# Expert-weight prefetch in a two-layer mixer and MoE trunk: a tenth unit slot, earlier first loads, and expert loops unrolled on the tensor engine

A Trainium2 kernel in raw Bass, reviewed for correctness before it was run.

## The reference

~~~python
import math
import jax, jax.numpy as jnp
from jax import lax
import numpy as np
D_MODEL = 2048
BATCH = 1
SEQ = 256
DEPTH = 2
CHUNK = 64
D_MIX = D_MODEL
N_MIXERS = 4
GROUP_W = D_MIX // N_MIXERS
LRU_HEADS = 4
LRU_BLOCK = GROUP_W // LRU_HEADS
LRU_CONV = 4
LRU_C = 8.0
SCONV_W = 3
GLA_HEADS = 4
GLA_DK = GROUP_W // (2 * GLA_HEADS)
GLA_DV = GROUP_W // GLA_HEADS
GLA_RANK = 16
GLA_TAU = 16.0
ATT_HEADS = 4
ATT_HD = GROUP_W // ATT_HEADS
ATT_PREV_CHUNKS = 8
ATT_BAND = ATT_PREV_CHUNKS + 1
REL_CLIP = 256
N_GROUPS = 4
EXPERTS_PER_GROUP = 4
N_EXPERTS = N_GROUPS * EXPERTS_PER_GROUP
TOP_K = 2
D_EXPERT = D_MODEL // 4
LN_EPS = 1e-5
RMS_EPS = 1e-6
DN_ALPHA = (2 * DEPTH) ** 0.25
DN_BETA = (8 * DEPTH) ** -0.25
IN_SPLITS = (GROUP_W, GROUP_W,
             GROUP_W, GROUP_W, GROUP_W,
             GLA_HEADS * GLA_DK, GLA_HEADS * GLA_DK, GROUP_W, GROUP_W, GLA_RANK,
             GROUP_W, GROUP_W, GROUP_W)
D_IN = sum(IN_SPLITS)
SPLIT_POINTS = tuple(int(p) for p in np.cumsum(IN_SPLITS)[:-1])
kernel_name = 'hybrid_parallel_mixers_hier_moe_deepnorm'
def layer_norm(x, g, b):
    xf = x.astype(jnp.float32)
    mu = jnp.mean(xf, -1, keepdims=True)
    var = jnp.mean(jnp.square(xf - mu), -1, keepdims=True)
    return ((xf - mu) * lax.rsqrt(var + LN_EPS)).astype(x.dtype) * g + b
def causal_dwconv(x, w):
    k, c = w.shape
    return lax.conv_general_dilated(x, w[:, None, :].astype(x.dtype), window_strides=(1,),
                                    padding=[(k - 1, 0)],
                                    dimension_numbers=('NWC', 'WIO', 'NWC'),
                                    feature_group_count=c)
def rg_lru(u, w_a, b_a, w_x, b_x, lam):
    bn, s, _ = u.shape
    ub = u.reshape(bn, s, LRU_HEADS, LRU_BLOCK)
    r = jax.nn.sigmoid(jnp.einsum('bshi,hij->bshj', ub, w_a).reshape(bn, s, GROUP_W) + b_a)
    i = jax.nn.sigmoid(jnp.einsum('bshi,hij->bshj', ub, w_x).reshape(bn, s, GROUP_W) + b_x)
    log_a = (-LRU_C * r.astype(jnp.float32)) * jax.nn.softplus(-lam.astype(jnp.float32))
    a = jnp.exp(log_a)
    mult = jnp.sqrt(-jnp.expm1(2.0 * log_a))
    bterm = mult * (i * u).astype(jnp.float32)
    def combine(c1, c2):
        a1, b1 = c1
        a2, b2 = c2
        return a1 * a2, a2 * b1 + b2
    _, h = lax.associative_scan(combine, (a, bterm), axis=1)
    return h.astype(u.dtype)
def gla(q, k, v, g, a_lr, w_a2, b_a2, norm_w):
    f32 = jnp.float32
    bn, s, _ = q.shape
    nc = s // CHUNK
    q = q.reshape(bn, nc, CHUNK, GLA_HEADS, GLA_DK).astype(f32) * (GLA_DK ** -0.5)
    k = k.reshape(bn, nc, CHUNK, GLA_HEADS, GLA_DK).astype(f32)
    v = v.reshape(bn, nc, CHUNK, GLA_HEADS, GLA_DV).astype(f32)
    log_alpha = jax.nn.log_sigmoid((a_lr @ w_a2 + b_a2).astype(f32)) / GLA_TAU
    log_alpha = log_alpha.reshape(bn, nc, CHUNK, GLA_HEADS, GLA_DK)
    bcum = jnp.cumsum(log_alpha, axis=2)
    b_last = bcum[:, :, -1]
    q_dec = q * jnp.exp(bcum)
    k_inv = k * jnp.exp(-bcum)
    k_end = k * jnp.exp(b_last[:, :, None] - bcum)
    scores = jnp.einsum('bnthk,bnshk->bnhts', q_dec, k_inv)
    causal = jnp.tril(jnp.ones((CHUNK, CHUNK), dtype=bool))
    scores = jnp.where(causal, scores, 0.0)
    o_intra = jnp.einsum('bnhts,bnshv->bnthv', scores, v)
    chunk_kv = jnp.einsum('bnshk,bnshv->nbhkv', k_end, v)
    decay = jnp.exp(b_last).transpose(1, 0, 2, 3)
    def step(state, inp):
        d, kv = inp
        return state * d[..., None] + kv, state
    s0 = jnp.zeros((bn, GLA_HEADS, GLA_DK, GLA_DV), f32)
    _, prev = lax.scan(step, s0, (decay, chunk_kv))
    o_inter = jnp.einsum('bnthk,nbhkv->bnthv', q_dec, prev)
    o = o_intra + o_inter
    o = o * lax.rsqrt(jnp.mean(o * o, -1, keepdims=True) + RMS_EPS)
    o = o.reshape(bn, s, GROUP_W).astype(g.dtype) * norm_w
    return o * jax.nn.silu(g)
def chunk_local_attention(q, k, v, rel_bias):
    f32 = jnp.float32
    bn, s, _ = q.shape
    nc = s // CHUNK
    q = q.reshape(bn, nc, CHUNK, ATT_HEADS, ATT_HD)
    k = k.reshape(bn, nc, CHUNK, ATT_HEADS, ATT_HD)
    v = v.reshape(bn, nc, CHUNK, ATT_HEADS, ATT_HD)
    pad = ((0, 0), (ATT_PREV_CHUNKS, 0), (0, 0), (0, 0), (0, 0))
    kp = jnp.pad(k, pad)
    vp = jnp.pad(v, pad)
    band_idx = jnp.arange(nc)[:, None] + jnp.arange(ATT_BAND)[None, :]
    kb = kp[:, band_idx].reshape(bn, nc, ATT_BAND * CHUNK, ATT_HEADS, ATT_HD)
    vb = vp[:, band_idx].reshape(bn, nc, ATT_BAND * CHUNK, ATT_HEADS, ATT_HD)
    scores = jnp.einsum('bnqhd,bnkhd->bnhqk', q, kb).astype(f32) * (ATT_HD ** -0.5)
    qpos = jnp.arange(CHUNK)
    kpos = jnp.arange(ATT_BAND * CHUNK) - ATT_PREV_CHUNKS * CHUNK
    rel_idx = jnp.clip(qpos[:, None] - kpos[None, :], -REL_CLIP, REL_CLIP) + REL_CLIP
    bias = rel_bias[:, rel_idx].astype(f32)
    valid = (jnp.arange(nc)[:, None] - ATT_PREV_CHUNKS + jnp.arange(ATT_BAND)[None, :]) >= 0
    valid = jnp.repeat(valid, CHUNK, axis=1)
    scores = jnp.where(valid[None, :, None, None, :], scores + bias, -jnp.inf)
    p = jax.nn.softmax(scores, axis=-1).astype(v.dtype)
    o = jnp.einsum('bnhqk,bnkhd->bnqhd', p, vb)
    return o.reshape(bn, s, GROUP_W)
def hier_moe(x, w_rg, b_rg, w_re, b_re, w_gate, w_up, w_down):
    f32 = jnp.float32
    bn, s, d = x.shape
    xt = x.reshape(-1, d)
    g_prob = jax.nn.softmax((xt @ w_rg).astype(f32) + b_rg.astype(f32), axis=-1)
    g_val, g_idx = lax.top_k(g_prob, 1)
    e_logits = ((xt @ w_re).astype(f32) + b_re.astype(f32)).reshape(-1, N_GROUPS, EXPERTS_PER_GROUP)
    g_onehot = jax.nn.one_hot(g_idx[:, 0], N_GROUPS, dtype=f32)
    e_in_group = jnp.einsum('tg,tge->te', g_onehot, e_logits)
    e_val, e_loc = lax.top_k(e_in_group, TOP_K)
    e_w = jax.nn.softmax(e_val, axis=-1) * g_val
    e_idx = g_idx * EXPERTS_PER_GROUP + e_loc
    combine = jnp.sum(jax.nn.one_hot(e_idx, N_EXPERTS, dtype=f32) * e_w[..., None], axis=1)
    combine = combine.astype(x.dtype)
    out = jnp.zeros_like(xt)
    for e in range(N_EXPERTS):
        h = jax.nn.silu(xt @ w_gate[e]) * (xt @ w_up[e])
        out = out + combine[:, e:e + 1] * (h @ w_down[e])
    return out.reshape(bn, s, d)
def setup_inputs(seed: int = 0) -> dict:
    key = jax.random.key(seed)
    ks = jax.random.split(key, 32)
    f32 = jnp.float32
    L = DEPTH
    def nrm(k, shape, scale):
        return jax.random.normal(k, shape, f32) * scale
    a_c = jax.random.uniform(ks[9], (L, GROUP_W), f32, 0.9, 0.999)
    a_base = a_c ** (1.0 / LRU_C)
    lru_lam = jnp.log(a_base) - jnp.log1p(-a_base)
    return {
        'x': nrm(ks[0], (BATCH, SEQ, D_MODEL), 1.0),
        'ln0_g': 1.0 + nrm(ks[1], (D_MODEL,), 0.02),
        'ln0_b': nrm(ks[2], (D_MODEL,), 0.02),
        'w_in': nrm(ks[3], (L, D_MODEL, D_IN), D_MODEL ** -0.5),
        'conv_a_w': nrm(ks[4], (L, LRU_CONV, GROUP_W), LRU_CONV ** -0.5),
        'conv_a_b': nrm(ks[5], (L, GROUP_W), 0.02),
        'lru_wa': nrm(ks[6], (L, LRU_HEADS, LRU_BLOCK, LRU_BLOCK), LRU_BLOCK ** -0.5),
        'lru_ba': nrm(ks[7], (L, GROUP_W), 0.02),
        'lru_wx': nrm(ks[8], (L, LRU_HEADS, LRU_BLOCK, LRU_BLOCK), LRU_BLOCK ** -0.5),
        'lru_bx': nrm(ks[10], (L, GROUP_W), 0.02),
        'lru_lam': lru_lam,
        'conv_b_w': nrm(ks[11], (L, SCONV_W, GROUP_W), SCONV_W ** -0.5),
        'gla_wa2': nrm(ks[12], (L, GLA_RANK, GLA_HEADS * GLA_DK), GLA_RANK ** -0.5),
        'gla_ba2': nrm(ks[13], (L, GLA_HEADS * GLA_DK), 0.02),
        'gla_norm_w': 1.0 + nrm(ks[14], (L, GROUP_W), 0.02),
        'att_rel_bias': nrm(ks[15], (L, ATT_HEADS, 2 * REL_CLIP + 1), 0.1),
        'w_out': nrm(ks[16], (L, D_MIX, D_MODEL), DN_BETA * D_MIX ** -0.5),
        'ln1_g': 1.0 + nrm(ks[17], (L, D_MODEL), 0.02),
        'ln1_b': nrm(ks[18], (L, D_MODEL), 0.02),
        'w_rg': nrm(ks[19], (L, D_MODEL, N_GROUPS), D_MODEL ** -0.5),
        'b_rg': nrm(ks[20], (L, N_GROUPS), 0.01),
        'w_re': nrm(ks[21], (L, D_MODEL, N_EXPERTS), D_MODEL ** -0.5),
        'b_re': nrm(ks[22], (L, N_EXPERTS), 0.01),
        'w_gate': nrm(ks[23], (L, N_EXPERTS, D_MODEL, D_EXPERT), D_MODEL ** -0.5),
        'w_up': nrm(ks[24], (L, N_EXPERTS, D_MODEL, D_EXPERT), D_MODEL ** -0.5),
        'w_down': nrm(ks[25], (L, N_EXPERTS, D_EXPERT, D_MODEL), DN_BETA * D_EXPERT ** -0.5),
        'ln2_g': 1.0 + nrm(ks[26], (L, D_MODEL), 0.02),
        'ln2_b': nrm(ks[27], (L, D_MODEL), 0.02),
    }
def reference(x, ln0_g, ln0_b, w_in, conv_a_w, conv_a_b, lru_wa, lru_ba, lru_wx, lru_bx, lru_lam,
              conv_b_w, gla_wa2, gla_ba2, gla_norm_w, att_rel_bias, w_out, ln1_g, ln1_b,
              w_rg, b_rg, w_re, b_re, w_gate, w_up, w_down, ln2_g, ln2_b):
    h = layer_norm(x, ln0_g, ln0_b)
    for l in range(DEPTH):
        z = h @ w_in[l]
        (a_x, a_g, b_b, b_c, b_h, c_q, c_k, c_v, c_g, c_a, d_q, d_k, d_v) = jnp.split(z, SPLIT_POINTS, axis=-1)
        u = causal_dwconv(a_x, conv_a_w[l]) + conv_a_b[l]
        y_a = rg_lru(u, lru_wa[l], lru_ba[l], lru_wx[l], lru_bx[l], lru_lam[l]) * jax.nn.gelu(a_g)
        y_b = b_b * causal_dwconv(b_c * b_h, conv_b_w[l])
        y_c = gla(c_q, c_k, c_v, c_g, c_a, gla_wa2[l], gla_ba2[l], gla_norm_w[l])
        y_d = chunk_local_attention(d_q, d_k, d_v, att_rel_bias[l])
        mix = jnp.concatenate([y_a, y_b, y_c, y_d], axis=-1) @ w_out[l]
        h = layer_norm(DN_ALPHA * h + mix, ln1_g[l], ln1_b[l])
        ffn = hier_moe(h, w_rg[l], b_rg[l], w_re[l], b_re[l], w_gate[l], w_up[l], w_down[l])
        h = layer_norm(DN_ALPHA * h + ffn, ln2_g[l], ln2_b[l])
    return h
_drawn_inputs = setup_inputs
def setup_inputs(seed=0):
    import zlib
    import numpy as np
    out = dict(_drawn_inputs(seed))
    spreads = {}
    factors = {'conv_a_b': 3.297,
     'lru_ba': 64.0,
     'lru_bx': 59.693,
     'gla_wa2': 3.016,
     'gla_ba2': 8.0,
     'gla_norm_w': 8.0,
     'att_rel_bias': 8.0,
     'b_rg': 8.0,
     'b_re': 25.691}
    for name, (base, spread) in spreads.items():
        noise = np.random.default_rng([zlib.crc32(name.encode()), seed]).standard_normal(out[name].shape)
        drawn = base * np.exp(spread * noise) if base else spread * noise
        out[name] = __import__('jax').numpy.asarray(drawn.astype(out[name].dtype))
    for name, factor in factors.items():
        out[name] = (out[name] * factor).astype(out[name].dtype)
    return out
~~~

## The kernel before

This version passed the check below.

Parts that the change does not touch are left out, as marked.

~~~python
from contextlib import ExitStack
import itertools
import numpy as np
import concourse.bass as bass
from concourse import mybir
F32 = mybir.dt.float32
F32R = mybir.dt.float32r
I32 = mybir.dt.int32
U32 = mybir.dt.uint32
ALU = mybir.AluOpType
ACT = mybir.ActivationFunctionType
AX = mybir.AxisListType
P = 128
BLK = 32
KB = 256
BIG = 3.0e38
NEG = -1.0e30
W_IN = [("cqk", 2560), ("ax", 0), ("cv", 3072), ("dq", 4112), ("dk", 4624), ("cg", 3584), ("dv", 5136),
        ("ag", 512), ("bc", 1536), ("bh", 2048), ("bb", 1024)]
TOKEN_MAJOR = ("cv", "dv")
C_A = 4096
RANK = 16
MIX_K = (8, 0, 12, 4)
ROWS = {"conv_a_w": (0, 16), "conv_a_b": (16, 4), "lru_ba": (20, 4), "lru_bx": (24, 4), "lru_lam": (28, 4),
        "conv_b_w": (32, 12), "gla_ba2": (44, 2), "gla_norm_w": (46, 4)}
NROWS = 50
class Signal:
    def __init__(self, sem, per_layer):
        self.sem, self.per_layer = sem, per_layer
    def at(self, layer, k):
        return layer * self.per_layer + k
def trunk(nc, x, ln0_g, ln0_b, w_in, conv_a_w, conv_a_b, lru_wa, lru_ba, lru_wx, lru_bx, lru_lam, conv_b_w,
          gla_wa2, gla_ba2, gla_norm_w, att_rel_bias, w_out, ln1_g, ln1_b, w_rg, b_rg, w_re, b_re,
          w_gate, w_up, w_down, ln2_g, ln2_b, out):
    _, T, D = x.shape
    L, E = w_gate.shape[0], w_gate.shape[1]
    F = w_gate.shape[3]
    KD = D // P
    KF = F // P
    NT = T // P
    CH = 64
    HEADS = 4
    G = w_rg.shape[2]
    NR = G + E
    NB_MAX = 2 * T // BLK + E
    N_IN = len(W_IN)
    N_OUT = D // 512
    NQ = 4 * (N_IN + N_OUT)
    UNITS = 6
    AHEAD = 3
    SLOTS = 9
    PER_E = 6
    FIXED = 2
    assert NQ % UNITS == 0 and T == 256 and D == 2048 and F == 512
    ALPHA = float((2 * L) ** 0.25)
    LN_EPS, RMS_EPS = 1e-5, 1e-6
    LRU_C, TAU = 8.0, 16.0
    ctx = ExitStack()
    with ctx:
        def sb(name, shape, dt=F32):
            return ctx.enter_context(nc.sbuf_tensor(name, shape, dt))
        def semaphore(name):
            return ctx.enter_context(nc.semaphore(name))
        def signal(name, per_layer):
            return Signal(semaphore(name), per_layer)
        h = sb("h", [P, NT, D])
        room_at = (nc.sbuf_base + 31) // 32 * 32
        room = sb("room", [P, 184 * KB])
        ring_at, arena_at = room_at, room_at + 96 * 1024
        SLOT_KIB = (64, 80, 112, 0, 16, 128, 32, 48, 96)
        def part(name, shape, at):
            return nc.alloc_sbuf_tensor_at(name, shape, F32R, offset=at)
        def area(kib, words):
            return room[:, (96 + kib) * KB:(96 + kib) * KB + words]
        def unit(kib):
            return area(kib, 1024)
        def late(kib, words):
            return room[:, (64 + kib) * KB:(64 + kib) * KB + words]
        def blocks(ap, n):
            return ap.rearrange("p (b t) -> p b t", b=n)
        hT_hi = part("hT_hi", [P, KD, T], arena_at)
        hT_lo = part("hT_lo", [P, KD, T], arena_at + 16 * 1024)
        w_hi = [part(f"w_hi_{i}", [P, 4, 512], at) for i, at in enumerate(
            (arena_at + 32 * 1024, arena_at + 40 * 1024, ring_at + 48 * 1024, ring_at + 56 * 1024))]
        w_lo = [part(f"w_lo_{i}", [P, 4, 512], ring_at + 8 * 1024 * i) for i in range(UNITS)]
        hT = late(0, KD * T).rearrange("p (k t) -> p k t", k=KD)
        r_u, r_r, r_i, r_t = (late(4 * i, 1024) for i in range(4))
        mixT = late(16, KD * T).rearrange("p (k t) -> p k t", k=KD)
        gb_in = late(16, 2 * D).rearrange("p (m n) -> p m n", m=2)
        c_qk, a_qT, b_c = unit(48), unit(48), unit(48)
        c_aT, c_wa2 = area(52, T), area(53, 256)
        c_wca = area(54, KD * 32).rearrange("p (k r) -> p k r", k=KD)
        c_sq, b_p = unit(52), unit(52)
        a_PT = blocks(area(52, HEADS * 384), HEADS)
# ... lines 95 to 142 left out
        mv = sb("mv", [P, NT, 2])
        rstd = sb("rstd", [P, NT, 2])
        sums, mean_neg, eps_col = sb("sums", [P, NT, 5]), sb("mean_neg", [P, NT]), sb("eps_col", [P, 1])
        nmax, rsum = sb("nmax", [P, 2, HEADS]), sb("rsum", [P, 2, HEADS])
        blast = sb("blast", [P, 8])
        br = sb("br", [P, NR])
        def small(at, shape):
            n = int(np.prod(shape))
# ... lines 151 to 164 left out
        M = small(294, (3, NT, 16))
# ... lines 166 to 170 left out
        table_by = area(54, 512).rearrange("p (r e n) -> p r e n", r=2, e=16)
        t32 = sb("t32", [P, 2, NT, 16])
        hot_2 = sb("hot_2", [P, 2, NT, BLK])
        over = sb("over", [P, 16, T // BLK - 1])
        carry = sb("carry", [P, 1])
        tabi = sb("tabi", [P, 6, 16], I32)
        first_key = sb("first_key", [P, 16])
        ps = ctx.enter_context(nc.psum_tensor("ps", [P, 8, 512], F32))
        def banks(b, n):
            return ps[:, b:b + n, :].rearrange("p b n -> p (b n)")
        def w_raw(i):
            return room[:, i * 2048:i * 2048 + 2048].rearrange("p (k n) -> p k n", k=4)
        def slot_words(u):
            at = SLOT_KIB[u % SLOTS] * KB
            return room[:, at:at + 4096]
        def unit_gu(u):
            return slot_words(u).rearrange("p (m k n) -> p m k n", m=2, k=4)
        def unit_down(u):
            return slot_words(u).rearrange("p (f n) -> p f n", f=2)
        w_loaded = [semaphore(f"w_loaded_{i}") for i in range(UNITS)]
        w_rounded, w_split, w_used = (signal(n, NQ) for n in ("w_rounded", "w_split", "w_used"))
        unit_loaded = [semaphore(f"unit_loaded_{s}") for s in range(SLOTS)]
        x_loaded = [[semaphore(f"x_loaded_{t}{i}") for i in range(2)] for t in range(NT)]
        par_loaded, lnc_loaded, lnc0_loaded = semaphore("par_loaded"), semaphore("lnc_loaded"), semaphore("lnc0_loaded")
        mask_ready = signal("mask_ready", 1)
        small_loaded, bias_loaded = signal("small_loaded", 16 * 5), signal("bias_loaded", 16)
        pads_ready = semaphore("pads_ready")
        router_loaded = signal("router_loaded", 16 * 4)
        lru_loaded = signal("lru_loaded", 16 * 2)
        gb_in_loaded = semaphore("gb_in_loaded")
        gb1_loaded = signal("gb1_loaded", 32)
        stored = semaphore("stored")
        consts = semaphore("consts")
        par_T, par_ready = semaphore("par_T"), semaphore("par_ready")
        sp_in, sp_exp, cs_ready = semaphore("sp_in"), semaphore("sp_exp"), semaphore("cs_ready")
        eps_ready = semaphore("eps_ready")
        sc_last, last_added, std_last = (
            signal("sc_last", 4 * NT), signal("last_added", 4 * NT), signal("std_last", NT))
        var_ready, std_ready = semaphore("var_ready"), semaphore("std_ready")
        xn_ready = [semaphore(f"xn_ready_{t}") for t in range(NT)]
        xnT_done, hT_act, hT_dve = (semaphore(n) for n in ("xnT_done", "hT_act", "hT_dve"))
        h_ready = semaphore("h_ready")
        hT_rounded, hT_split = signal("hT_rounded", 5), signal("hT_split", 5)
        z_evac = signal("z_evac", 2 * (N_IN - 1))
        out_first, res_add = signal("out_first", 1), signal("res_add", 2 * N_OUT)
        att_scores, att_max, att_exp, att_prob = (signal(n, 1) for n in ("att_scores", "att_max", "att_exp", "att_prob"))
# ... lines 217 to 221 left out
        kv_done, state_ready, go_done, sq_ready, ms_done, ms_sqrt, rs_done, gla_done = (
            signal(n, 1) for n in ("kv_done", "state_ready", "go_done", "sq_ready", "ms_done", "ms_sqrt", "rs_done",
                                   "gla_done"))
        u_ready, gates_done, gates_free, at_ready, om_ready, mult_ready, lru_done = (
            signal(n, 1) for n in ("u_ready", "gates_done", "gates_free", "at_ready", "om_ready", "mult_ready",
                                   "lru_done"))
# ... lines 228 to 232 left out
        fold_ready = semaphore("fold_ready")
# ... lines 234 to 236 left out
        weighed_ready, place_done, y_rest = semaphore("weighed_ready"), semaphore("place_done"), semaphore("y_rest")
# ... lines 238 to 240 left out
        hot_ready, xrow_done, xrow_ready, xT_done, xe_ready, gu_done, sg_ready, hm_ready, hmT_done, hmT_ready = (
            semaphore(n) for n in ("hot_ready", "xrow_done", "xrow_ready", "xT_done", "xe_ready", "gu_done",
                                   "sg_ready", "hm_ready", "hmT_done", "hmT_ready"))
        y_done, y_ready, place_ready, sc_done, added = (
            semaphore(n) for n in ("y_done", "y_ready", "place_ready", "sc_done", "added"))
        gu_quarter, y_half = [semaphore(f"gu_quarter_{i}") for i in range(3)], semaphore("y_half")
        block = ctx.enter_context(nc.Block())
        def expert_row(eng, row, e):
            lo, hi = {0: (1, T // BLK), 1: (0, 4096), 2: (0, E - 1), 3: (1, 4096), 4: (E, NB_MAX), 5: (E - 1, 4096)}[row]
            return eng.value_load(tabi[0:1, row, bass.ds(e, 1)], min_val=lo, max_val=hi)
        def bank_order(head):
            return (head % 2) * 2 + head // 2
# ... lines 253 to 263 left out
        def _(eng):
            def load_quarter(l, n):
                s, q = n // 4, n % 4
                if s < N_IN:
                    c0 = W_IN[s][1]
                    src = w_in[l, :, c0:c0 + 512].rearrange("(p k) n -> p k n", k=KD)[:, 4 * q:4 * q + 4, :]
                else:
                    c0, k0 = (s - N_IN) * 512, MIX_K[q]
                    src = w_out[l, :, c0:c0 + 512].rearrange("(k p) n -> p k n", p=P)[:, k0:k0 + 4, :]
                if n >= UNITS:
                    eng.wait_ge(w_used.sem, w_used.at(l, n - UNITS + 1))
                eng.dma_start(w_raw(n % UNITS), src).then_inc(w_loaded[n % UNITS], 16)
            def load_entry(l):
                if l:
                    last_block = expert_row(eng, 3, E - 1)
                    eng.wait_ge(gu_done, last_block)
                for n in range(2):
                    load_quarter(l, n)
                if l:
                    eng.wait_ge(y_done, last_block)
                for n in range(2, UNITS):
                    load_quarter(l, n)
                if l == 0:
                    for v in range(2 * L):
                        for m in range(2):
                            src = ((ln1_g, ln1_b), (ln2_g, ln2_b))[v % 2][m][v // 2]
                            eng.dma_start(lnc[:, v + 1, m, :], src.rearrange("(p k) -> p k", k=KD)).then_inc(lnc_loaded, 16)
                    for m in range(1, L):
                        load_parameters(eng, m)
                eng.wait_ge(pads_ready, l + 1)
                for c in range(4):
                    eng.dma_start(c_wa2[32 * c:32 * c + RANK, :], gla_wa2[l]).then_inc(small_loaded.sem, 16)
                eng.dma_start(c_wca[:, :, 0:RANK], w_in[l, :, C_A:C_A + RANK].rearrange("(p k) n -> p k n", k=KD)
                              ).then_inc(small_loaded.sem, 16)
                load_vectors(*((ln0_g, ln0_b) if l == 0 else (ln2_g[l - 1], ln2_b[l - 1])))
            def load_vectors(g, b):
                for m, v in enumerate((g, b)):
                    eng.dma_start(gb_in[:, m, :], v.rearrange("(o n) -> o n", o=1).to_broadcast([P, D])
                                  ).then_inc(gb_in_loaded, 16)
            for t in range(NT):
                for i in range(2):
                    eng.dma_start(h[:, t, 1024 * i:1024 * i + 1024], x[0, t * P:t * P + P, 1024 * i:1024 * i + 1024]
                                  ).then_inc(x_loaded[t][i], 16)
            load_entry(0)
            for l in range(L):
                for m, w in enumerate((lru_wa, lru_wx)):
                    eng.dma_start(r_w[:, m, :, :], w[l].rearrange("h i j -> i h j")).then_inc(lru_loaded.sem, 16)
                for n in range(UNITS, 18):
                    load_quarter(l, n)
                eng.wait_ge(gsc_done.sem, gsc_done.at(l, 1))
                rb = att_rel_bias[l]
                src = bass.AP(tensor=rb.tensor, offset=rb.offset + P + 1,
                              ap=[[1, P], [att_rel_bias.shape[2], HEADS], [1, T]])
                eng.dma_start(blocks(a_H, HEADS), src).then_inc(bias_loaded.sem, 16)
                for n in range(18, 40):
                    load_quarter(l, n)
                eng.wait_ge(att_pT.sem, att_pT.at(l, 1))
                eng.dma_start(wr[:, :, 0:G], w_rg[l].rearrange("(p k) g -> p k g", k=KD)).then_inc(router_loaded.sem, 16)
                eng.dma_start(wr[:, :, G:NR], w_re[l].rearrange("(p k) g -> p k g", k=KD)).then_inc(router_loaded.sem, 16)
                eng.dma_start(br[:, 0:G], b_rg[l:l + 1].to_broadcast([P, G])).then_inc(router_loaded.sem, 16)
                eng.dma_start(br[:, G:NR], b_re[l:l + 1].to_broadcast([P, E])).then_inc(router_loaded.sem, 16)
                for n in range(40, NQ):
                    load_quarter(l, n)
                eng.wait_ge(mix_split.sem, mix_split.at(l, 4))
                def weights(w, e):
                    if e < FIXED:
                        return w[l, e]
                    return w.rearrange("l e a b -> (l e) a b")[bass.ds(l * E + number, 1)].rearrange("o a b -> (o a) b")
                for u in range(PER_E * E):
                    e, i = u // PER_E, u % PER_E
                    if u == SLOTS:
                        eng.wait_ge(rows_zero.sem, rows_zero.at(l, 1))
                        eng.dma_start(gain_1, ln1_g[l:l + 1].to_broadcast([P, D])).then_inc(gb1_loaded.sem, 16)
                        eng.dma_start(shift_rows[0:P:BLK, :], ln1_b[l].rearrange("(c n) -> c n", c=4)).then_inc(gb1_loaded.sem, 16)
                    if e == FIXED and i == 0:
                        eng.wait_ge(tab_ready.sem, tab_ready.at(l, 1))
                    if e >= FIXED and i == 0:
                        number = expert_row(eng, 2, e)
                    if u >= SLOTS:
                        if u == SLOTS:
                            eng.wait_ge(tab_first.sem, tab_first.at(l, 1))
                        if u == SLOTS or (u - SLOTS) % PER_E == 0:
                            last_block = expert_row(eng, 3, (u - SLOTS) // PER_E)
                        eng.wait_ge((*gu_quarter, gu_done, y_half, y_done)[(u - SLOTS) % PER_E], last_block)
                    elif u == 2:
                        eng.wait_ge(w_used.sem, w_used.at(l, 4 * N_IN))
                    elif u == 3:
                        eng.wait_ge(w_used.sem, w_used.at(l, NQ - 4))
                    elif u == 4:
                        eng.wait_ge(w_used.sem, w_used.at(l, NQ - 2))
                    elif u == 6:
                        eng.wait_ge(w_used.sem, w_used.at(l, NQ))
                    if i < 4:
                        for m, w in enumerate((w_gate, w_up)):
                            src = weights(w, e).rearrange("(p k) n -> p k n", k=KD)
                            eng.dma_start(unit_gu(u)[:, m], src[:, 4 * i:4 * i + 4, :]).then_inc(unit_loaded[u % SLOTS], 16)
                    else:
                        src = weights(w_down, e).rearrange("(k p) n -> p k n", p=P)
                        for f in range(2):
                            eng.dma_start(unit_down(u)[:, f, :], src[:, 2 * (i - 4) + f, :]
                                          ).then_inc(unit_loaded[u % SLOTS], 16)
                if l + 1 < L:
                    load_entry(l + 1)
                else:
                    eng.wait_ge(y_done, expert_row(eng, 3, E - 1))
                    load_vectors(ln2_g[l], ln2_b[l])
            eng.wait_ge(h_ready, NT * L + 1)
            eng.dma_start(out[0, 0:P, :], h[:, 0, :]).then_inc(stored, 16)
            for i in range(2):
                sl = slice(i * D // 2, (i + 1) * D // 2)
                eng.wait_ge(h_ready, NT * L + 2 + i)
                eng.dma_start(out[0, P:T, sl], h[:, 1, sl]).then_inc(stored, 16)
            eng.wait_ge(stored, 16 * 3)
# ... lines 377 to 379 left out
        def _(eng):
# ... lines 381 to 414 left out
            for l in range(L):
# ... lines 416 to 419 left out
                eng.wait_ge(gb_in_loaded, 32 * (l + 1))
                eng.wait_ge(w_used.sem, w_used.at(l, 21))
                affine(gb_in)
                if l + 1 < L:
# ... lines 424 to 427 left out
        def _(eng):
            def round_w(l, n):
                if n >= 4:
                    eng.wait_ge(w_used.sem, w_used.at(l, n - 3))
                eng.wait_ge(w_loaded[n % UNITS], 16 * (l * (NQ // UNITS) + n // UNITS + 1))
                eng.activation(w_hi[n % 4][:], w_raw(n % UNITS), ACT.Copy).then_inc(w_rounded.sem, 1)
            def root(n, t):
# ... lines 435 to 466 left out
            for m, v in enumerate((ln0_g, ln0_b)):
                eng.dma_start(lnc[:, 0, m, :], v.rearrange("(p k) -> p k", k=KD)).then_inc(lnc0_loaded, 16)
            load_parameters(eng, 0)
            eng.drain().then_inc(added, 16)
# ... lines 471 to 475 left out
            for l in range(L):
# ... lines 477 to 479 left out
                def evacuate(s, dst, func=ACT.Copy, scale=1.0):
                    b = 2 * (s % 2)
                    eng.wait_ge(w_used.sem, w_used.at(l, 4 * s + 4))
                    for i in range(2):
                        eng.activation(dst[:, i * 512:i * 512 + 512], ps[:, b + i, :], func, scale=scale
# ... lines 485 to 573 left out
                rounds(39, 41)
                eng.wait_ge(lru_done.sem, lru_done.at(l, 1))
                round_mix(0)
                rounds(41, 43)
                evacuate(9, b_h)
                rounds(43, 47)
                eng.wait_ge(w_used.sem, w_used.at(l, 4 * N_IN))
                round_mix(12)
                eng.wait_ge(mixb_ready.sem, mixb_ready.at(l, 2))
# ... lines 583 to 609 left out
                copy_of(first_gathered.sem, first_gathered.at(l, 1), xrow, 3, first_rows.sem)
                eng.wait_ge(tab_first.sem, tab_first.at(l, 1))
                g0, nb = expert_row(eng, 1, 0), expert_row(eng, 4, 0)
                with eng.Fori(0, nb) as j:
                    g = g0 + j
                    eng.wait_ge(gu_done, g + 1)
                    eng.activation(sgate, ps[:, 0, 0:P], ACT.Silu).then_inc(sg_ready, 1)
                    copy_of(xrow_done, g + 1, xrow, 3, xrow_ready)
# ... lines 618 to 621 left out
                    eng.drain()
                    eng.wait_ge(y_done, g + 1)
                    eng.activation(y_hi[:], ps[:, 2, :], ACT.Identity, scale=slot_weight).then_inc(y_ready, 1)
                eng.activation(sums[:, 0, 4:5], eps_col[:], ACT.Sqrt)
# ... lines 626 to 640 left out
        def _(eng):
# ... lines 642 to 665 left out
            for l in range(L):
                def project(s, first, end, between=None):
                    name, b = W_IN[s][0], 2 * (s % 2)
                    if first == 0 and s >= 2:
                        eng.wait_ge(z_evac.sem, z_evac.at(l, 2 * (s - 2) + 2))
                    for q in range(first, end):
# ... lines 672 to 674 left out
                        for ks, o in itertools.product(parts, range(2 if name in TOKEN_MAJOR else 4)):
                            if s == 0 and o == 0:
                                eng.wait_ge(hT_split.sem, hT_split.at(l, q + 2 if q else ks[0] // 2 + 1))
                            for k in ks:
                                kk = 4 * q + k
# ... lines 680 to 689 left out
                            if between and (q, o) in between:
                                between[q, o]()
                        last.then_inc(w_used.sem, 1)
                project(0, 0, 4)
                if l == 0:
# ... lines 695 to 821 left out
                for c in range(N_OUT):
                    s = N_IN + c
                    b = 2 * (s % 2)
                    if c == 0:
                        eng.wait_ge(z_evac.sem, z_evac.at(l, 2 * (N_IN - 1)))
                    elif c >= 2:
                        eng.wait_ge(res_add.sem, res_add.at(l, 2 * (c - 2) + 2))
# ... lines 829 to 838 left out
                    if c < N_OUT - 1:
                        for q in range(4):
                            if c == 0:
                                eng.wait_ge(mix_split.sem, mix_split.at(l, q + 1))
                            elif c == 1 and q == 0:
                                eng.wait_ge(mixb_ready.sem, mixb_ready.at(l, 2))
                            half(q, 0)
                            half(q, 1).then_inc(w_used.sem, 1)
                    else:
                        for q in range(4):
                            last = half(q, 0)
                        last.then_inc(out_first.sem, 1)
                        for q in range(4):
                            if q == 3:
                                turn_half(0)
                            half(q, 1).then_inc(w_used.sem, 1)
                    if c == 1:
                        eng.wait_ge(wr_ready.sem, wr_ready.at(l, 1))
# ... lines 857 to 865 left out
                eng.matmul(ps[:, 1, 32:48], ones[:], M[:, 2, 0, :], start=False, stop=False)
                eng.matmul(ps[:, 1, 32:48], ones[:], M[:, 2, 1, :], start=False, stop=True).then_inc(ranks_done.sem, 1)
                keep_busy(4, 7)
                def gather(ready, count, done):
# ... lines 870 to 882 left out
                def scatter_rows(bank, c, t):
                    r0 = BLK * c
                    for i, y in enumerate((y_hi, y_lo)):
                        last = eng.matmul(ps[:, bank, :], place[r0:r0 + BLK, t * P:t * P + P], y[r0:r0 + BLK, :],
                                          start=(i == 0), stop=(i == 1), tile_position=(r0, 0))
# ... lines 888 to 897 left out
                    eng.wait_ge(weighed_ready, g + 1)
                    for t in range(NT):
                        for c in range(4):
                            r0 = BLK * c
                            last = eng.matmul(ps[r0:r0 + BLK, 1, P + t * P:P + t * P + P], marked[:, t, :], ident[:],
                                              start=True, stop=True, tile_position=(0, r0))
                    for t in range(NT):
                        for c in range(4):
                            r0 = BLK * c
                            last = eng.matmul(ps[r0:r0 + BLK, 1, P + T:P + T + 1], weighed[:, t, :], ones[:, 0:1],
                                              start=(t == 0), stop=(t == 1), tile_position=(0, r0))
                    last.then_inc(place_done, 1)
                def expert_block(g, first_unit, period):
                    def loaded(u):
                        per_layer = len(range(u % SLOTS, PER_E * E, SLOTS))
                        eng.wait_ge(unit_loaded[u % SLOTS], period * 64 + 32 * (per_layer * l + u // SLOTS + 1))
                    eng.wait_ge(xe_ready, g + 1)
                    for i in range(4):
                        u = first_unit + i
                        loaded(u)
                        for k in range(4):
                            x0 = (4 * k + i) * BLK
                            for c in range(4):
                                r0 = BLK * c
                                last = eng.matmul(ps[r0:r0 + BLK, 0, 0:2 * P], xe[:, x0:x0 + BLK],
                                                  unit_gu(u)[:, :, k, c * P:c * P + P],
                                                  start=(i == 0 and k == 0), stop=(i == 3 and k == 3), tile_position=(0, r0))
                        if i < 3:
                            last.then_inc(gu_quarter[i], 1)
                    last.then_inc(gu_done, 1)
                    gather(hot_ready, g + 1, xrow_done)
                    scatter(g, 0)
# ... lines 930 to 933 left out
                    for f in range(KF):
                        u = first_unit + 4 + f // 2
                        if f % 2 == 0:
                            loaded(u)
                        for c in range(4):
                            r0 = BLK * c
                            last = eng.matmul(ps[r0:r0 + BLK, 2, :], hmT[:, BLK * f:BLK * f + BLK],
                                              unit_down(u)[:, f % 2, c * 512:c * 512 + 512],
                                              start=(f == 0), stop=(f == KF - 1), tile_position=(0, r0))
                        if f == 1:
                            last.then_inc(y_half, 1)
                            scatter(g, 1)
                            place_block(g)
                    last.then_inc(y_done, 1)
                eng.wait_ge(hk_ready.sem, hk_ready.at(l, NT))
                gather(first_hot.sem, first_hot.at(l, 1), first_gathered.sem)
                eng.wait_ge(tab_first.sem, tab_first.at(l, 1))
                g0, nb = expert_row(eng, 1, 0), expert_row(eng, 4, 0)
                turn_rows(first_rows.sem, first_rows.at(l, 1), first_turned.sem)
                def expert(e, first_unit, period):
                    if first_unit == PER_E * FIXED:
                        eng.wait_ge(tab_ready.sem, tab_ready.at(l, 1))
                    n, g1 = expert_row(eng, 0, e), expert_row(eng, 1, e)
                    with eng.Fori(0, n) as j:
                        expert_block(g1 + j, first_unit, period)
                with eng.Fori(0, E // 3) as period:
                    for i in range(3):
                        expert(period * 3 + i, PER_E * i, period)
                expert(E - 1, PER_E * (E - 1), 0)
                eng.wait_ge(place_ready, g0 + nb + l + 1)
                eng.wait_ge(y_rest, g0 + nb + 1)
                for t in range(NT):
                    for c in range(4):
                        r0 = BLK * c
                        if t == 0:
                            eng.wait_ge(added, (g0 + nb) * 8 + c + 13)
                        scatter_rows(4 - 4 * t + c, c, t).then_inc(sc_last.sem, 1)
                if l + 1 < L:
                    eng.wait_ge(last_added.sem, last_added.at(l, 4 * NT))
                    keep_busy(4, 0)
                    turn(2 * l + 2, range(8))
                    after_turn(2 * l + 2)
        @block.vector
        def _(eng):
            def tt(o, a, b, op):
                return eng.tensor_tensor(o, a, b, op)
            def ts(o, a, s1, s2, op0, op1=None):
                return eng.tensor_scalar(o, a, s1, s2, op0, op1) if op1 is not None else eng.tensor_scalar(o, a, s1, None, op0)
            def split_w(l, n):
                eng.wait_ge(w_rounded.sem, w_rounded.at(l, n + 1))
                tt(w_lo[n % UNITS][:], w_raw(n % UNITS), w_hi[n % 4][:].bitcast(F32), ALU.subtract
                   ).then_inc(w_split.sem, 1)
            def variance(t, eps):
                eng.drain()
                eng.bn_aggr(mv[:, t, :], stats[:, t, :, :].rearrange("p c s -> p (c s)"))
                eng.drain()
                ts(rstd[:, t, 1:2], mv[:, t, 1:2], eps, None, ALU.add).then_inc(var_ready, 1)
            def normalize(n, t):
                eng.wait_ge(std_ready, var_count(n, t))
# ... lines 993 to 1001 left out
            def entry(l):
                def rest(q, k0=0):
                    eng.wait_ge(hT_rounded.sem, hT_rounded.at(l, q + 2 if q else k0 // 2 + 1))
                    k = slice(4 * q + k0, 4 * q + (4 if q else k0 + 2))
                    tt(hT_lo[:, k, :], hT[:, k, :], hT_hi[:, k, :].bitcast(F32), ALU.subtract).then_inc(hT_split.sem, 1)
# ... lines 1007 to 1037 left out
            def softplus():
# ... lines 1039 to 1059 left out
                ts(cs[:], s3, LRU_C, None, ALU.mult)
                ts(csn[:], s3, -LRU_C, None, ALU.mult).then_inc(cs_ready, 1)
            eng.wait_ge(consts, 1)
            eng.tensor_reduce(fold[:], ident[:].rearrange("p (c n) -> p n c", c=4), AX.X, ALU.add).then_inc(fold_ready, 1)
# ... lines 1064 to 1067 left out
            for l in range(L):
# ... lines 1069 to 1195 left out
                eng.wait_ge(z_evac.sem, z_evac.at(l, 16))
                tt(mixT[:, 0:4, :].rearrange("p k t -> p (k t)"), r_u, r_g, ALU.mult).then_inc(lru_done.sem, 1)
                eng.memset(wr[:, :, NR:32], 0.0)
                def rest_mix(n, k):
                    eng.wait_ge(mix_rounded.sem, mix_rounded.at(l, n))
                    tt(mix_lo[k][:], mixT[:, k:k + 4, :], mix_hi[k][:].bitcast(F32), ALU.subtract
                       ).then_inc(mix_split.sem, 1)
                splits(37, 39)
                rest_mix(1, 8)
# ... lines 1205 to 1221 left out
                splits(46, 47)
                eng.wait_ge(w_used.sem, w_used.at(l, 4 * N_IN))
                for i in range(2):
                    tt(mixT[:, 4 + 2 * i:6 + 2 * i, :].rearrange("p k t -> p (k t)"), b_cv[:, i * 512:i * 512 + 512],
# ... lines 1226 to 1235 left out
                for c in range(N_OUT - 1):
                    splits(49 + 4 * c, min(51 + 4 * c, NQ))
                    eng.wait_ge(w_used.sem, w_used.at(l, 4 * (N_IN + c) + 4))
                    residual(c, 0)
                    splits(51 + 4 * c, min(52 + 4 * c, NQ))
# ... lines 1241 to 1258 left out
                normalize(2 * l + 1, 0)
                eng.wait_ge(w_used.sem, w_used.at(l, NQ))
                residual(N_OUT - 1, 1)
                variance(1, LN_EPS)
# ... lines 1263 to 1267 left out
                eng.wait_ge(lgp_done.sem, lgp_done.at(l, NT))
                eng.memset(shift_rows, 0.0).then_inc(rows_zero.sem, 1)
                eng.wait_ge(logits_done.sem, logits_done.at(l, 1))
                tt(lg.rearrange("p t r e -> p t (r e)"), ps[:, 5, 0:NT * NR].rearrange("p (t n) -> p t n", t=NT),
# ... lines 1272 to 1323 left out
                eng.scalar_tensor_tensor(tabi[:, 5, 0:1], total[:, 0, :], 1.0, carry[:], ALU.subtract, ALU.add
                                         ).then_inc(tab_first.sem, 1)
                tt(sorted_by, key.rearrange("p (o n) -> p o n", o=1).to_broadcast([P, 16, 16]),
                   key.rearrange("p (e o) -> p e o", o=1).to_broadcast([P, 16, 16]), ALU.is_gt)
# ... lines 1328 to 1388 left out
                def hidden(g):
                    eng.wait_ge(sg_ready, g + 1)
                    tt(hmid, sgate, ps[:, 0, P:2 * P], ALU.mult).then_inc(hm_ready, 1)
                eng.wait_ge(gb1_loaded.sem, gb1_loaded.at(l, 32))
                eng.wait_ge(hk_ready.sem, hk_ready.at(l, NT))
                tt(h[:, 0, :], h[:, 0, :], gain_1, ALU.mult)
                eng.tensor_copy(y_hi[:], shift_rows)
                eng.drain()
                tt(y_lo[:], shift_rows, y_hi[:].bitcast(F32), ALU.subtract)
                ts(place[:], slot_of[:].to_broadcast([P, T]), 0.0, None, ALU.is_equal).then_inc(place_ready, 1)
                eng.wait_ge(tab_first.sem, tab_first.at(l, 1))
                g0, nb = expert_row(eng, 1, 0), expert_row(eng, 4, 0)
                tt(carry[:], carry[:], total[:, 0, :], ALU.add)
# ... lines 1402 to 1416 left out
                eng.tensor_copy(tabi[:, 0:3, FIXED:], tabf[:, :, FIXED:])
                tt(tabi[:, 3, FIXED:], tabf[:, 0, FIXED:], tabf[:, 1, FIXED:], ALU.add).then_inc(tab_ready.sem, 1)
                with eng.Fori(0, nb - 1) as j:
                    g = g0 + j
# ... lines 1421 to 1459 left out
                for i in range(1 + t):
                    sl = slice(i * D // (1 + t), (i + 1) * D // (1 + t))
                    eng.scalar_tensor_tensor(h[:, t, sl], h[:, t, sl], rstd[:, t, 1:2], gb_in[:, 1, sl], ALU.mult, ALU.add
                                             ).then_inc(h_ready, 1)
_INS = ['x', 'ln0_g', 'ln0_b', 'w_in', 'conv_a_w', 'conv_a_b', 'lru_wa', 'lru_ba', 'lru_wx', 'lru_bx', 'lru_lam',
        'conv_b_w', 'gla_wa2', 'gla_ba2', 'gla_norm_w', 'att_rel_bias', 'w_out', 'ln1_g', 'ln1_b', 'w_rg', 'b_rg',
        'w_re', 'b_re', 'w_gate', 'w_up', 'w_down', 'ln2_g', 'ln2_b']
def kernel(**inputs):
    import numpy as _np
    import concourse.bacc as _bacc
    from concourse import mybir as _mybir
    from concourse.bass_utils import run_bass_kernel_spmd as _run
    nc = _bacc.Bacc("TRN2", target_bir_lowering=False, num_devices=1)
    arrays, args = {}, []
    for name in _INS:
        a = _np.ascontiguousarray(inputs[name])
        arrays[f"in_{name}_dram"] = a
        args.append(nc.dram_tensor(f"in_{name}_dram", a.shape, _mybir.dt.from_np(a.dtype), kind="ExternalInput").ap())
    args.append(nc.dram_tensor("out_0_dram", inputs["x"].shape, _mybir.dt.float32, kind="ExternalOutput").ap())
    trunk(nc, *args)
    r = _run(nc, [arrays], core_ids=[0])
    return r.results[0]["out_0_dram"]
~~~

## The change

The change gives the ring of expert-weight units a tenth 16 KiB slot in a new tensor `spare`, paid for by shrinking the DMA scratch. The first four units of each layer are now issued between the projection-weight quarters, units 1 to 3 each after a wait for whatever last used its slot. Ten slots no longer divide three experts' 18 units, so the tensor engine's period loop becomes a Python loop over all 16 experts with constant semaphore targets. The next layer's first two weight quarters now wait for `y_half` instead of `gu_done`.

~~~diff
--- before.py
+++ after.py
@@ -47,11 +47,12 @@
     N_OUT = D // 512
     NQ = 4 * (N_IN + N_OUT)
     UNITS = 6
     AHEAD = 3
-    SLOTS = 9
+    SLOTS = 10
     PER_E = 6
     FIXED = 2
+    AHEAD_OF = {24: 0, 44: 1, 54: 2, 57: 3}
     assert NQ % UNITS == 0 and T == 256 and D == 2048 and F == 512
     ALPHA = float((2 * L) ** 0.25)
     LN_EPS, RMS_EPS = 1e-5, 1e-6
     LRU_C, TAU = 8.0, 16.0
@@ -65,10 +66,11 @@
             return Signal(semaphore(name), per_layer)
         h = sb("h", [P, NT, D])
         room_at = (nc.sbuf_base + 31) // 32 * 32
         room = sb("room", [P, 184 * KB])
+        spare = sb("spare", [P, 16 * KB])
         ring_at, arena_at = room_at, room_at + 96 * 1024
-        SLOT_KIB = (64, 80, 112, 0, 16, 128, 32, 48, 96)
+        SLOT_KIB = (None, 64, 80, 112, 0, 16, 128, 32, 48, 96)
         def part(name, shape, at):
             return nc.alloc_sbuf_tensor_at(name, shape, F32R, offset=at)
         def area(kib, words):
             return room[:, (96 + kib) * KB:(96 + kib) * KB + words]
@@ -180,10 +182,10 @@
             return ps[:, b:b + n, :].rearrange("p b n -> p (b n)")
         def w_raw(i):
             return room[:, i * 2048:i * 2048 + 2048].rearrange("p (k n) -> p k n", k=4)
         def slot_words(u):
-            at = SLOT_KIB[u % SLOTS] * KB
-            return room[:, at:at + 4096]
+            at = SLOT_KIB[u % SLOTS]
+            return spare[:] if at is None else room[:, at * KB:at * KB + 4096]
         def unit_gu(u):
             return slot_words(u).rearrange("p (m k n) -> p m k n", m=2, k=4)
         def unit_down(u):
             return slot_words(u).rearrange("p (f n) -> p f n", f=2)
@@ -275,9 +277,9 @@
                 eng.dma_start(w_raw(n % UNITS), src).then_inc(w_loaded[n % UNITS], 16)
             def load_entry(l):
                 if l:
                     last_block = expert_row(eng, 3, E - 1)
-                    eng.wait_ge(gu_done, last_block)
+                    eng.wait_ge(y_half, last_block)
                 for n in range(2):
                     load_quarter(l, n)
                 if l:
                     eng.wait_ge(y_done, last_block)
@@ -295,8 +297,51 @@
                     eng.dma_start(c_wa2[32 * c:32 * c + RANK, :], gla_wa2[l]).then_inc(small_loaded.sem, 16)
                 eng.dma_start(c_wca[:, :, 0:RANK], w_in[l, :, C_A:C_A + RANK].rearrange("(p k) n -> p k n", k=KD)
                               ).then_inc(small_loaded.sem, 16)
                 load_vectors(*((ln0_g, ln0_b) if l == 0 else (ln2_g[l - 1], ln2_b[l - 1])))
+            expert_regs = {}
+            def weights(w, l, e):
+                if e < FIXED:
+                    return w[l, e]
+                return w.rearrange("l e a b -> (l e) a b")[bass.ds(l * E + expert_regs["number"], 1)
+                                                           ].rearrange("o a b -> (o a) b")
+            def load_unit(l, u):
+                e, i = u // PER_E, u % PER_E
+                if u == SLOTS:
+                    eng.wait_ge(rows_zero.sem, rows_zero.at(l, 1))
+                    eng.dma_start(gain_1, ln1_g[l:l + 1].to_broadcast([P, D])).then_inc(gb1_loaded.sem, 16)
+                    eng.dma_start(shift_rows[0:P:BLK, :], ln1_b[l].rearrange("(c n) -> c n", c=4)).then_inc(gb1_loaded.sem, 16)
+                if e == FIXED and i == 0:
+                    eng.wait_ge(tab_ready.sem, tab_ready.at(l, 1))
+                if e >= FIXED and i == 0:
+                    expert_regs["number"] = expert_row(eng, 2, e)
+                if u >= SLOTS:
+                    if u == SLOTS:
+                        eng.wait_ge(tab_first.sem, tab_first.at(l, 1))
+                    if u == SLOTS or (u - SLOTS) % PER_E == 0:
+                        expert_regs["last_block"] = expert_row(eng, 3, (u - SLOTS) // PER_E)
+                    eng.wait_ge((*gu_quarter, gu_done, y_half, y_done)[(u - SLOTS) % PER_E], expert_regs["last_block"])
+                elif u == 1:
+                    eng.wait_ge(lru_done.sem, lru_done.at(l, 1))
+                elif u == 2:
+                    eng.wait_ge(mix_split.sem, mix_split.at(l, 4))
+                elif u == 3:
+                    eng.wait_ge(w_used.sem, w_used.at(l, 4 * N_IN))
+                elif u == 4:
+                    eng.wait_ge(w_used.sem, w_used.at(l, NQ - 4))
+                elif u == 5:
+                    eng.wait_ge(w_used.sem, w_used.at(l, NQ - 2))
+                elif u == 7:
+                    eng.wait_ge(w_used.sem, w_used.at(l, NQ))
+                if i < 4:
+                    for m, w in enumerate((w_gate, w_up)):
+                        src = weights(w, l, e).rearrange("(p k) n -> p k n", k=KD)
+                        eng.dma_start(unit_gu(u)[:, m], src[:, 4 * i:4 * i + 4, :]).then_inc(unit_loaded[u % SLOTS], 16)
+                else:
+                    src = weights(w_down, l, e).rearrange("(k p) n -> p k n", p=P)
+                    for f in range(2):
+                        eng.dma_start(unit_down(u)[:, f, :], src[:, 2 * (i - 4) + f, :]
+                                      ).then_inc(unit_loaded[u % SLOTS], 16)
             def load_vectors(g, b):
                 for m, v in enumerate((g, b)):
                     eng.dma_start(gb_in[:, m, :], v.rearrange("(o n) -> o n", o=1).to_broadcast([P, D])
                                   ).then_inc(gb_in_loaded, 16)
@@ -316,53 +361,21 @@
                               ap=[[1, P], [att_rel_bias.shape[2], HEADS], [1, T]])
                 eng.dma_start(blocks(a_H, HEADS), src).then_inc(bias_loaded.sem, 16)
                 for n in range(18, 40):
                     load_quarter(l, n)
+                    if n in AHEAD_OF:
+                        load_unit(l, AHEAD_OF[n])
                 eng.wait_ge(att_pT.sem, att_pT.at(l, 1))
                 eng.dma_start(wr[:, :, 0:G], w_rg[l].rearrange("(p k) g -> p k g", k=KD)).then_inc(router_loaded.sem, 16)
                 eng.dma_start(wr[:, :, G:NR], w_re[l].rearrange("(p k) g -> p k g", k=KD)).then_inc(router_loaded.sem, 16)
                 eng.dma_start(br[:, 0:G], b_rg[l:l + 1].to_broadcast([P, G])).then_inc(router_loaded.sem, 16)
                 eng.dma_start(br[:, G:NR], b_re[l:l + 1].to_broadcast([P, E])).then_inc(router_loaded.sem, 16)
                 for n in range(40, NQ):
                     load_quarter(l, n)
-                eng.wait_ge(mix_split.sem, mix_split.at(l, 4))
-                def weights(w, e):
-                    if e < FIXED:
-                        return w[l, e]
-                    return w.rearrange("l e a b -> (l e) a b")[bass.ds(l * E + number, 1)].rearrange("o a b -> (o a) b")
-                for u in range(PER_E * E):
-                    e, i = u // PER_E, u % PER_E
-                    if u == SLOTS:
-                        eng.wait_ge(rows_zero.sem, rows_zero.at(l, 1))
-                        eng.dma_start(gain_1, ln1_g[l:l + 1].to_broadcast([P, D])).then_inc(gb1_loaded.sem, 16)
-                        eng.dma_start(shift_rows[0:P:BLK, :], ln1_b[l].rearrange("(c n) -> c n", c=4)).then_inc(gb1_loaded.sem, 16)
-                    if e == FIXED and i == 0:
-                        eng.wait_ge(tab_ready.sem, tab_ready.at(l, 1))
-                    if e >= FIXED and i == 0:
-                        number = expert_row(eng, 2, e)
-                    if u >= SLOTS:
-                        if u == SLOTS:
-                            eng.wait_ge(tab_first.sem, tab_first.at(l, 1))
-                        if u == SLOTS or (u - SLOTS) % PER_E == 0:
-                            last_block = expert_row(eng, 3, (u - SLOTS) // PER_E)
-                        eng.wait_ge((*gu_quarter, gu_done, y_half, y_done)[(u - SLOTS) % PER_E], last_block)
-                    elif u == 2:
-                        eng.wait_ge(w_used.sem, w_used.at(l, 4 * N_IN))
-                    elif u == 3:
-                        eng.wait_ge(w_used.sem, w_used.at(l, NQ - 4))
-                    elif u == 4:
-                        eng.wait_ge(w_used.sem, w_used.at(l, NQ - 2))
-                    elif u == 6:
-                        eng.wait_ge(w_used.sem, w_used.at(l, NQ))
-                    if i < 4:
-                        for m, w in enumerate((w_gate, w_up)):
-                            src = weights(w, e).rearrange("(p k) n -> p k n", k=KD)
-                            eng.dma_start(unit_gu(u)[:, m], src[:, 4 * i:4 * i + 4, :]).then_inc(unit_loaded[u % SLOTS], 16)
-                    else:
-                        src = weights(w_down, e).rearrange("(k p) n -> p k n", p=P)
-                        for f in range(2):
-                            eng.dma_start(unit_down(u)[:, f, :], src[:, 2 * (i - 4) + f, :]
-                                          ).then_inc(unit_loaded[u % SLOTS], 16)
+                    if n in AHEAD_OF:
+                        load_unit(l, AHEAD_OF[n])
+                for u in range(4, PER_E * E):
+                    load_unit(l, u)
                 if l + 1 < L:
                     load_entry(l + 1)
                 else:
                     eng.wait_ge(y_done, expert_row(eng, 3, E - 1))
@@ -906,12 +919,12 @@
                             r0 = BLK * c
                             last = eng.matmul(ps[r0:r0 + BLK, 1, P + T:P + T + 1], weighed[:, t, :], ones[:, 0:1],
                                               start=(t == 0), stop=(t == 1), tile_position=(0, r0))
                     last.then_inc(place_done, 1)
-                def expert_block(g, first_unit, period):
+                def expert_block(g, first_unit):
                     def loaded(u):
                         per_layer = len(range(u % SLOTS, PER_E * E, SLOTS))
-                        eng.wait_ge(unit_loaded[u % SLOTS], period * 64 + 32 * (per_layer * l + u // SLOTS + 1))
+                        eng.wait_ge(unit_loaded[u % SLOTS], 32 * (per_layer * l + u // SLOTS + 1))
                     eng.wait_ge(xe_ready, g + 1)
                     for i in range(4):
                         u = first_unit + i
                         loaded(u)
@@ -949,18 +962,14 @@
                 gather(first_hot.sem, first_hot.at(l, 1), first_gathered.sem)
                 eng.wait_ge(tab_first.sem, tab_first.at(l, 1))
                 g0, nb = expert_row(eng, 1, 0), expert_row(eng, 4, 0)
                 turn_rows(first_rows.sem, first_rows.at(l, 1), first_turned.sem)
-                def expert(e, first_unit, period):
-                    if first_unit == PER_E * FIXED:
+                for e in range(E):
+                    if e == FIXED:
                         eng.wait_ge(tab_ready.sem, tab_ready.at(l, 1))
                     n, g1 = expert_row(eng, 0, e), expert_row(eng, 1, e)
                     with eng.Fori(0, n) as j:
-                        expert_block(g1 + j, first_unit, period)
-                with eng.Fori(0, E // 3) as period:
-                    for i in range(3):
-                        expert(period * 3 + i, PER_E * i, period)
-                expert(E - 1, PER_E * (E - 1), 0)
+                        expert_block(g1 + j, PER_E * e)
                 eng.wait_ge(place_ready, g0 + nb + l + 1)
                 eng.wait_ge(y_rest, g0 + nb + 1)
                 for t in range(NT):
                     for c in range(4):
@@ -1468,9 +1477,9 @@
     import numpy as _np
     import concourse.bacc as _bacc
     from concourse import mybir as _mybir
     from concourse.bass_utils import run_bass_kernel_spmd as _run
-    nc = _bacc.Bacc("TRN2", target_bir_lowering=False, num_devices=1)
+    nc = _bacc.Bacc("TRN2", target_bir_lowering=False, num_devices=1, dynamic_dma_scratch_size=256)
     arrays, args = {}, []
     for name in _INS:
         a = _np.ascontiguousarray(inputs[name])
         arrays[f"in_{name}_dram"] = a
~~~

## The check

The check is the build for the chip, then a run in the instruction-level simulator with its race detector on. The run must end, and the outputs must be finite and agree with the reference within bounds. The ways it can end:

A. it passes
B. a data race: two accesses to the same memory (SBUF, PSUM or DRAM) that nothing orders, a PSUM bank conflict among them
C. a semaphore race: a wait that different increments can meet, or an increment or clear that is not ordered with a wait and can change what the wait sees
D. deadlock or hang: instructions wait on each other for ever, whether the build finds the cycle, the simulator stops, or the run times out
E. NaN or inf turns up in an output or on the way
F. wrong values: finite, but they differ from the reference by more than the check allows
G. a read of memory that was never written or still holds another tile's data, or an access out of bounds
H. the build refuses the kernel: no space, an operand or instruction that the hardware rules do not allow, or a check of the builder such as low-precision accumulation
I. the chip stops the program with an error

## The review, before the run

**Slot map.** `SLOT_KIB` gains a leading `None`, so each old first-pass unit moves up by one, and the waits move with it:
- Unit 4 takes 0–16 KiB, which held quarters 54 and 55. It waits for `NQ - 4` = 56.
- Unit 5 takes 16–32 (quarters 56, 57) and waits for 58. Unit 6 at 128–144 (`w_hi[0]`, `w_hi[1]`) is covered by the same wait.
- Units 7, 8 and 9 (32, 48, 96) follow `NQ`.

All of these match the old waits.

**Early units.**
- Unit 0 goes to `spare` with no wait. In layer 1 its last user was unit 90, and `load_entry` has already waited for `y_half` and `y_done` of the last block.
- Unit 2 (80–96, `mixT`) still waits for `mix_split` 4.
- Unit 3 (112–128, `hT_lo`) waits for `w_used` 44 and follows unit 2 in program order.

**Least trusted place: unit 1.** Its slot, 64–80, used to wait for `mix_split` 4 and now waits for `lru_done`.
- The visible tenants are `hT` and `r_u, r_r, r_i, r_t`. The last read shown is `tt(mixT[:, 0:4, :]..., r_u, r_g, ALU.mult).then_inc(lru_done.sem, 1)`.
- The mix operands cannot be there. The old unit 0 could be written at `w_used` 54, while the last output column reads them until 60.
- `b_h` is evacuated after `lru_done`, and its address is not shown, nor is that of `b_cv`. An alias onto `r_*` would race.
- The `b_` buffers that are visible sit at 144 KiB and above. An alias is therefore unlikely.

**Semaphore counts.** A unit adds 2 × 16 = 32. Of 96 units, slots 0–5 receive 10 per layer and slots 6–9 receive 9. `len(range(u % SLOTS, PER_E * E, SLOTS))` gives exactly those numbers, so `32 * (per_layer * l + u // SLOTS + 1)` is exact without the `period` term. Repeated `Fori` trips meet the same constant again.

**Reuse waits.** Unit u replaces unit u−10. `(u - SLOTS) % PER_E` picks that unit's signal, and `last_block` is refreshed at 10, 16, 22 and so on, for experts 0, 1, 2. Rows of experts past `FIXED` are read only after `tab_ready`, which is waited for at u = 12 on the loader and at `e == FIXED` on the tensor engine.

**Layer boundary.** Units 94 and 95 now sit at 0–16 and 16–32. Quarters 0 and 1 overwrite unit 94, whose last read is f = 1, where `y_half` is raised. `gu_done` would now be too early, and the change replaces it. Quarters 2–5 overwrite 95 and the older 87, after `y_done`. `gb_in` (unit 92) also follows `y_done`.

**Deadlock.**
- The loader's wait on `lru_done` comes after quarter 44. The vector engine needs only quarters up to the mid-30s by then.
- Quarter 54 already waits for `w_used` 49. Output column 0 reaches that only after `mix_split` 4, so unit 2's wait adds no cycle.
- `gb1_loaded` is still issued, at u = 10, before the loader waits on expert 0. The vector engine can therefore reach `tab_ready`.

**Space.** `h` 16, `room` 184 and `spare` 16 make 216 KiB. The Trainium skill's "SBUF — State Buffer" gives 224 KiB active per partition, less 16 KiB of descriptor scratch. The small tensors had 8 KiB before; with a 256-byte scratch they have 7.75. Not all of them are shown, so a total between those figures would be refused. The scratch serves GpSimd-issued DMAs, and every visible DMA is on the other queues.

**Shapes and registers.** `spare` has 4096 words, which suits both rearrangements. Only a few row registers are live per expert. The arithmetic is unchanged.

Chances: A 74%, B 9%, C 2%, D 3%, E 1%, F 2%, G 1%, H 7%, I 1%.

Forecast: A

## The result

The version passed the check. It also gave the right result on a Trainium2 chip.

## Which parts matter

Each of these was run through the same check:

- the change without its part at lines 320 to 364 (from `eng.wait_ge(att_pT.sem, att_pT.at(l, 1))`) of the kernel before: passed the check
- the change without its part at lines 910 to 954 (from `def expert_block(g, first_unit, period):`) of the kernel before: deadlocked ("DeadlockException: Deadlock detected! / simulate(): machine quiescent with 17 timeline(s) still parked — deadlock: /   core 0 I-2339: parked on SemWait { wait: SyncWait { sync_type: semaphore, id: 143, ant_name: Some("last_added"), wait_mode: sem_ge_imm, wait_value: Some(8), wait_reg: None }, receive_overhead_ns: 35 }")

## Why

**Slot placement.** `SLOT_KIB` gains a leading `None`, so units 1 to 9 take the addresses that units 0 to 8 had, and the first-pass waits on `w_used` move by one with them. The wait for `mix_split` 4 now stands at unit 2, and unit 1 waits for `lru_done`. Unit 4 at 0–16 KiB overwrites quarters 54 and 55 and waits for `w_used` 56. Unit 5 at 16–32 KiB overwrites quarters 56 and 57 and waits for 58. Left on their old indices, the `w_used` waits would each stand one unit sooner in the same queue, which holds loads back rather than releasing a slot too early.

The run without the part at lines 320 to 364 kept the old inline loop and still passed. With ten slots its conditions at `u == 2, 3, 4, 6` are late enough: 44 before unit 2, 56 before unit 3, 58 before unit 4, `NQ` before unit 6. The early issue is therefore not needed for correctness.

**Early units.** Unit 0 uses `spare`, which no weight quarter touches. In layer 1 its last user was unit 90. `load_entry` waits for `y_done` of the last block before that load.

Unit 1 waits on `lru_done`, raised by the last printed read of `r_u`. Left-out lines could hold other tenants of 64–80 KiB. The pass with the race detector on is the evidence that none is still live.

Units 2 and 3 add no new blocking. Quarter 54 already needs `w_used` 49, which output column 1 raises with its first quarter, after column 0's last quarter has waited for `mix_split` 4. Quarter 57 already needs 52, past the 44 that unit 3 asks for.

**Counts.** A unit adds 32. Of 96 units per layer, slots 0 to 5 get ten and slots 6 to 9 get nine. `len(range(u % SLOTS, PER_E * E, SLOTS))` yields those numbers. Slot 0 ends layer 0 at 320 and its first layer-1 target is 352; for slot 6 the figures are 288 and 320.

**The loop on the tensor engine.** With nine slots, three experts' 18 units filled each slot twice, which is what `period * 64` expressed. Ten slots do not divide 18.

The run without the part at lines 910 to 954 deadlocked. By its line range, that part restores `def expert(e, first_unit, period):`, while the calls four lines and more below it are outside the range. If those stay changed, `expert` is defined and never called. In code order the tensor engine then goes from `turn_rows` straight to `eng.wait_ge(place_ready, g0 + nb + l + 1)`. The activation loop stands at `eng.wait_ge(gu_done, g + 1)`, and the loader at unit 10 stands at `gu_quarter[0]`. In the printed lines, `expert_block` alone raises those two.

If the old calls came back as well (not run separately), the counts also fail. In period 4, `u` = 16 would ask slot 6 for 4·64 + 64 = 320, while layer 0 supplies 288.

So the run shows that this part cannot be dropped alone. It does not isolate the formula. The message names one waiter of 17, on `last_added`. The tensor engine's own wait on it comes after `place_ready`, so in the first reading the parked instruction probably belongs to lines left out.

**Layer boundary.** Units 94 and 95 now lie at 0–16 and 16–32 KiB, where unit 93 lay at 0–16 before. Quarters 0 and 1 overwrite unit 94, last read at `f == 1`, where `last.then_inc(y_half, 1)` stands. The old `gu_done` wait would come before those reads. Keeping it was not run.

**Every unit is consumed.** `expert_row` declares a minimum of 1 for row 0, so each expert should run at least one block and wait for its six units before their release is signalled. The lines that compute the counts are left out.

**Space.** The build accepted `spare` together with `dynamic_dma_scratch_size=256`. The build without that argument was not run.

## On a chip

A simulator pass alone does not show that the chip tolerates a reduced DMA scratch; the Trainium skill's "DMA: Bandwidth & Descriptors" says that software-generated descriptors live in a carveout of SBUF. Here the version also gave the right result on a Trainium2 chip, which settles it for that run. Whether any DMA in the left-out lines uses that carveout is not shown.

## The review in hindsight

The forecast was right. What decided it was the count of increments per slot ("slots 0–5 receive 10 per layer and slots 6–9 receive 9") together with the observation that `gu_done` would be too early once unit 94 occupies 0–16 KiB. The choice of `lru_done` for unit 1 as the least trusted place was sound. The run that kept `mix_split` there passed as well, so the runs show that both waits work and do not set one against the other.

One step rested on an assumption: "256-byte scratch" takes a unit that the argument does not state. The build bore out the space verdict. "every visible DMA is on the other queues" is a fair inference although the decorator of the loader's block is not printed: of the five printed blocks, three drive the activation, tensor and vector engines, and the one that calls `affine` presumably computes on GpSimd, which leaves the sync queue for the loader.

One detail was wrong: the review let output column 0 reach `w_used` 49. Column 0 ends at 48 and column 1 raises 49, which leaves its conclusion unchanged.

The review also did not ask what happens if an expert has no block, in which case its units could be released without being waited for. The `min_val` of 1 for row 0 in `expert_row` is the printed answer.

## What to carry to other kernels

When a ring changes its number of slots, recompute the slot of every unit, the increments each slot gets per pass, and which signal marks the last read of whatever now lies at each address. A rolled loop like the old one, whose body names fixed slots and adds a constant to its targets per trip, needs the units per trip to be a multiple of the slot count. Here the tensor engine's part of the change had to go in with the rest: the run without lines 910 to 954 deadlocked, though by its line range that run also left the experts uncalled. When a load moves earlier, check that its wait, or an earlier one on the same queue, covers every last reader and writer of the memory it overwrites, and that whatever raises that signal does not depend on a later load of the same queue.
